# A change to a kernel

A Trainium2 kernel in raw Bass. Each change is traced through the code before it is run; then its result is given, and at the end why.

## The inputs

From the reference program:

~~~python
D_MODEL = 1024
BATCH = 1
SEQ = 512
DEPTH = 1
CHUNK = 64
SGU_BLOCK = 128
D_A = 1024
A_GROUPS = 8
A_GROUP_DIM = D_A // A_GROUPS
D_B = 1024
POOL_WINDOWS = (2, 4, 8, 16)
B_GROUPS = len(POOL_WINDOWS)
B_GROUP_DIM = D_B // B_GROUPS
D_C = 1024
CONV_WIDTH = 3
N_BRANCH = 3
SPLIT_SIZES = (D_A, D_A, D_A, D_B, D_B, D_C, D_C, D_C, D_C, N_BRANCH * D_MODEL)
N_IN = sum(SPLIT_SIZES)
SPLIT_OFFSETS = tuple(int(o) for o in np.cumsum(SPLIT_SIZES)[:-1])
RMS_EPS = 1e-6
LN_EPS = 1e-5
DEPTH_2 = 2
N_EVEN = (DEPTH_2 + 1) // 2
N_ODD = DEPTH_2 // 2
EPS = 1e-6
W_A = 1024
S5_GROUP = 16
S5_GROUPS = W_A // S5_GROUP
S5_STATE = 64
S5_DT_MIN = 1e-3
S5_DT_MAX = 1e-1
W_B = 1024
CONV_K = 31
EV_INNER = W_A + W_B
EV_IN = 2 * W_A + 3 * W_B
GLA_HEADS = 4
GLA_DV = 2048
GLA_DK = GLA_DV // 2
GLA_HK = GLA_DK // GLA_HEADS
GLA_HV = GLA_DV // GLA_HEADS
GLA_LOWRANK = 16
GLA_TAU = 16.0
GLA_CHUNK = 64
OD_IN = 2 * GLA_DK + 2 * GLA_DV + GLA_LOWRANK
_drawn_inputs = setup_inputs
def setup_inputs(seed=0):
    out = dict(first_inputs(seed))
    for name, value in second_inputs(seed + 1).items():
        if name != "x":
            out[name + "_2"] = value
    return out
def setup_inputs(seed=0):
    import zlib
    import numpy as np
    out = dict(_drawn_inputs(seed))
    spreads = {}
    factors = {'sgu_ln_g': 4.017,
     'sgu_ln_b': 8.0,
     'sgu_b': 3.22,
     'pool_b': 8.0,
     'conv_b': 8.0,
     's5_lambda_re_2': 200.0,
     's5_b_glu_2': 8.0,
     'conv_ln_b_2': 3.204,
     's5_lambda_im_2': 28.376,
     's5_log_dt_2': 30.528,
     's5_b_re_2': 38.88,
     's5_b_im_2': 39.656,
     's5_c_re_2': 39.024,
     's5_c_im_2': 38.84}
    for name, (base, spread) in spreads.items():
        noise = np.random.default_rng([zlib.crc32(name.encode()), seed]).standard_normal(out[name].shape)
        drawn = base * np.exp(spread * noise) if base else spread * noise
        out[name] = __import__('jax').numpy.asarray(drawn.astype(out[name].dtype))
    for name, factor in factors.items():
        out[name] = (out[name] * factor).astype(out[name].dtype)
    return out
~~~

## The kernel

This version passes the check below. Parts that the changes do not touch are left out, as marked.

~~~python
from contextlib import ExitStack
import numpy as np
import concourse.bass as bass
from concourse import mybir
F32 = mybir.dt.float32
F32R = mybir.dt.float32r
U32 = mybir.dt.uint32
ALU = mybir.AluOpType
ACT = mybir.ActivationFunctionType
P = 128
SEQ = 512
D = 1024
KT = D // P
TT = SEQ // P
NC = 512
RING = 4
# ... lines 17 to 20 left out
CONV_K = 31
CPAD = CONV_K - 1
# ... lines 23 to 26 left out
T4 = 4
# ... lines 28 to 48 left out
def _add(name, chunks=0, side=0, a=0, d=0, lo=None):
    JOBS.append((name, chunks, side, a, d, lo))
# ... lines 51 to 82 left out
_add("u_t.0", side=4, lo=("h", 20))
_add("u_t.1", side=4, lo=("h", 24))
_add("b_vg.0", 4, 0, 4)
_add("b_vg.1", 4, 0, 4)
_section("a_in", a=4)
for _u in range(2):
    _add(f"s5_t.{_u}", side=1, a=4)
for _i in range(4):
    _add(f"s5_z.{_i}", side=1, a=4)
_add("b_vg.2", 4, 0, 4)
_add("b_vg.3", 4, 0, 4)
_section("a_z2", a=4)
_section("b_z2", a=4)
for _i in range(2):
    _add(f"s5_y.{_i}", side=4, a=4)
for _i in range(2):
# ... lines 99 to 109 stand in the diff
NAMES = [j[0] for j in JOBS]
def _sum(column, upto):
    return sum(j[column] for j in JOBS[:upto])
def chunks_before(name):
    return _sum(1, NAMES.index(name))
# ... lines 115 to 119 left out
def act_after(name, k=0):
    i = NAMES.index(name)
    return _sum(3, i) + (k if k else JOBS[i][3])
# ... lines 123 to 127 left out
PAIRED = {chunks_before(f"b_vg.{i}") + q for i in range(4) for q in range(4)}
def transfers(n, since=0):
    return sum(2 if m in PAIRED else 1 for m in range(n % RING, n + 1, RING) if m >= since)
SUM_FROM, SUM_TO = chunks_before("a_in.0"), chunks_before("ev_b.0")
# ... lines 132 to 137 left out
def out_at(last):
    return QK_AT if last else QK_AT + 4
def head_base(h):
    return h * HEAD_CHUNKS + (N_STATIC + 4)
def loaded(h, at, last=False):
    before = 16 * transfers(N_STATIC - RING) + 32
# ... lines 144 to 149 left out
        self.eng, self.sem, self.n, self.base = eng, sem, 0, 0
# ... lines 151 to 156 left out
def three_branch_s5_gla_kernel(nc, a, out):
    ctx = ExitStack()
    with ctx:
        def sem(name):
            return ctx.enter_context(nc.semaphore(name))
# ... lines 162 to 176 left out
        WH = put("WH", "WH", [RING, 2, NC], F32R)
        WL = put("WL", "WL", [RING, 2, NC], F32R)
        HH = put("HH", "HH", [KT, SEQ], F32R)
        HL = put("HL", "HL", [KT, SEQ], F32R)
        YH = put("YH", "YH", [KT, SEQ], F32R)
        YL = put("YL", "YL", [KT, SEQ], F32R)
# ... lines 183 to 221 left out
        STAT = put("STAT", "SMALL", [4, 4], skip=272)
        BNA = put("BNA", "SMALL", [4, 2], skip=336)
        EPS = put("EPS", "SMALL", [2], skip=368)
        BNS = put("BNS", "R6", [TT, 2, 6])
        CP = put("CP", "R1", [KT, CPAD + SEQ])
        UT = put("UT", "R2", [PAIRS, NCH])
        YA = put("YA", "R2", [KT, SEQ])
# ... lines 229 to 231 left out
        X1 = put("X1", "R3", [TT, D])
# ... lines 233 to 235 left out
        XN2 = put("XN2", "R5", [TT, D])
        MU = put("MU", "R6", [SEQ])
        RS = put("RS", "R6", [SEQ])
        ONES = put("ONES", "R6", [P], skip=2048)
        GLUV = put("GLUV", "R6", [2, NC], skip=4096)
        GATEV = put("GATEV", "R4", [2, NC])
        SQ = put("SQ", "R3", [KT, SEQ])
# ... lines 243 to 251 left out
        YO2 = put("YO2", "R2", [TT, D])
# ... lines 253 to 274 left out
        OH = put("OH", "YH", [4, SEQ], F32R)
        OL = put("OL", "YH", [4, SEQ], F32R, skip=8192)
# ... lines 277 to 280 left out
        PS = ctx.enter_context(nc.psum_tensor("PS", [P, 8, NC], F32))
        def bank(name, m):
            return PS[:, 4 * (NAMES.index(name) % 2) + m, :]
# ... lines 284 to 286 left out
        d_x1 = nc.dram_tensor("d_x1", [SEQ, D], F32, kind="Internal").ap()
# ... lines 288 to 290 left out
        banks_act, banks_dve, side_done = sem("banks_act"), sem("banks_dve"), sem("side_done")
        act_seq, dve_seq, pool_seq = sem("act_seq"), sem("dve_seq"), sem("pool_seq")
        h_hi, h_lo, y_hi, y_lo = sem("h_hi"), sem("h_lo"), sem("y_hi"), sem("y_lo")
        prm_in, lam_in, c_in, b_in, sg_in, ln_in, lam_wide, bs_in = (sem(n) for n in (
            "prm_in", "lam_in", "c_in", "b_in", "sg_in", "ln_in", "lam_wide", "bs_in"))
        pw_in, x_again, frow_in, wt_in, vt_in, t6_in, x1_out, x1_in, prow0_in = (sem(n) for n in (
            "pw_in", "x_again", "frow_in", "wt_in", "vt_in", "t6_in", "x1_out", "x1_in", "prow0_in"))
# ... lines 298 to 308 left out
        sgw_masked = sem("sgw_masked")
        tmp_free = sem("tmp_free")
        ya_ready, d_ready, yb_ready, pads = sem("ya_ready"), sem("d_ready"), sem("yb_ready"), sem("pads")
        cpads = sem("cpads")
        x1_done, xn1, sq1, std1, sq2, std2 = (sem(n) for n in (
# ... lines 314 to 321 stand in the diff
        gu_in = sem("gu_in")
        e_abs, g_scan, e_q, e_ke, e_d, dec_in, qd_done, kx_done, qx_done = (sem(n) for n in (
            "e_abs", "g_scan", "e_q", "e_ke", "e_d", "dec_in", "qd_done", "kx_done", "qx_done"))
        lr_out, g_out, kt_out, sc_out, d_out, o_out, ot_out = (sem(n) for n in (
            "lr_out", "g_out", "kt_out", "sc_out", "d_out", "o_out", "ot_out"))
# ... lines 327 to 333 left out
        sq5, std5, fin, fin_out, prow1_in = sem("sq5"), sem("std5"), sem("fin"), sem("fin_out"), sem("prow1_in")
        halves_done, y2_half, yg_done = sem("halves_done"), sem("y2_half"), sem("yg_done")
        def col(name, kt, n=1):
            c = 8 * VEC[name] + kt
# ... lines 338 to 344 stand in the diff
        def correction(b, ri, q, slot):
            seg = S[:, :, FB * b:FB * b + FB, :].rearrange("p r g (s j) -> p r g s j", j=SEG_CH)
            shape = [P, FB, SEG - 1, SEG_CH - 1]
            return (FIX[:, slot], seg[:, ri, :, 1:SEG, 0:SEG_CH - 1],
                    TAB[:, q, FB * b:FB * b + FB, 0:SEG_CH - 1].unsqueeze(2).to_broadcast(shape),
                    seg[:, ri ^ q, :, 0:SEG - 1, SEG_CH - 1:SEG_CH].to_broadcast(shape),
                    ALU.subtract if (ri, q) == (0, 1) else ALU.add)
        x_d = tokens(a["x"][0])
# ... lines 353 to 355 left out
        def _(sp):
# ... lines 357 to 359 left out
            rows = [("pool_b", 1), ("pool_scale", 1), ("conv_w", 3), ("conv_b", 1), ("norm_pre_2", 2), ("s5_b_glu_2", 1),
                    ("conv_b_2", 1), ("conv_ln_g_2", 1), ("conv_ln_b_2", 1), ("conv_b_pw_2", 1)]
            r0 = 8
            for name, n in rows:
# ... lines 364 to 389 left out
            def unit(name, src, col0, cols=NC):
                for q in range(4):
                    chunk(chunks_before(name) + q, src[q * 2 * P:(q + 1) * 2 * P, col0:col0 + cols])
            def vg_unit(i):
                unit(f"b_vg.{i}", ev_in, EV_IN["b_val"] + 256 * i, D + 256)
            def section(name, src, col0, rows=D):
                n0 = chunks_before(name + ".0")
                per = rows // (2 * P)
                if n0 < RING or summed(n0 + 4) or summed(n0 - 4):
                    for u in range(2):
                        if u and n0 < RING:
                            c_tables()
                        for q in range(per):
                            chunk(n0 + u * per + q, src[q * 2 * P:(q + 1) * 2 * P, col0 + u * NC:col0 + (u + 1) * NC])
                    return
                with sp.Fori(0, 2) as u:
                    for q in range(per):
                        slot = q % RING
                        sp.wait_ge(w_lo, u * per + (n0 + q - RING + 1))
                        sp.dma_start(WR[:, slot, :, :],
                                     src[q * 2 * P:(q + 1) * 2 * P, bass.ds(u * NC + col0, NC)]
                                     .rearrange("(k p) n -> p k n", p=P)).then_inc(w_loaded[slot], 16)
# ... lines 412 to 415 left out
            for m in (d_wt[:, 0], d_wt[:, 1], d_g[:, 0], d_g[:, 1], d_tm):
                for g in range(2):
                    rows, cols = slice(64 * g, 64 * g + 64), slice(64 - 64 * g, P - 64 * g)
                    sp.dma_start(m[rows, :, cols],
                                 TMP[rows, 0, 0:64].unsqueeze(1).to_broadcast([64, PAIRS, 64])).then_inc(zeros_out, 16)
# ... lines 421 to 425 left out
            sp.wait_ge(banks_act, act_after("w_t.3"))
# ... lines 427 to 432 left out
            sp.wait_ge(side_done, side_after("sgu.1"))
# ... lines 434 to 442 left out
            sp.wait_ge(side_done, side_after("pool.1"))
# ... lines 444 to 451 left out
            sp.dma_start(tokens(d_x1), X[:, :, :]).then_inc(x1_out, 16)
# ... lines 453 to 462 left out
            sp.wait_ge(side_done, side_after("s5_z.3"))
# ... lines 464 to 472 left out
            section("b_z2", ev_in, EV_IN["b_z2"])
            unit("glu.0", a["s5_w_glu_2"][0], 0)
            sp.wait_ge(weights_used, used_after("b_z2.1"))
            vt_in_half(1)
            t6_in_half(1)
# ... lines 478 to 488 stand in the diff
            od_in, od_out = a["od_w_in_2"][0], a["od_w_out_2"][0]
            def head_chunk(n, j, pieces):
                if summed(N_STATIC - 1) and n is N_STATIC and j < RING:
                    sp.wait_ge(w_neg, n + (j - RING + 1) - SUM_FROM)
# ... lines 493 to 507 left out
            def head(h, last):
# ... lines 509 to 513 left out
                if not last:
# ... lines 515 to 517 left out
                for u in range(2):
                    for q in range(2):
                        head_chunk(n, out_at(last) + 2 * u + q,
                                   [(0, NC, od_out[bass.ds(h * HV + q * 2 * P, 2 * P), u * NC:(u + 1) * NC])])
            with sp.Fori(0, HEADS - 1) as h:
                head(h, False)
            head(HEADS - 1, True)
            sp.wait_ge(ot_out, 4 * HEADS)
# ... lines 526 to 532 stand in the diff
            seq = Order(pool, pool_seq)
            seq.inc(pool.memset(ident[:, :], 0.0))
            seq.inc(pool.memset(MJ8[:, :, :], 1.0))
            pool.memset(EPS[:, 0:1], RMS_EPS).then_inc(consts, 1)
            pool.memset(EPS[:, 1:2], LN_EPS).then_inc(consts, 1)
# ... lines 538 to 552 left out
            pool.tensor_copy(PRL[96:P, :].rearrange("r (g j q) -> r g j q", g=2, j=T4),
                             PRS[96:P, :].rearrange("r (g q) -> r g q", g=2).unsqueeze(2).to_broadcast([32, 2, T4, S5_GROUP])
# ... lines 555 to 570 left out
            pool.wait_ge(banks_act, act_after("params"))
# ... lines 572 to 705 left out
            pool.wait_ge(sq_used, KT)
            pool.wait_ge(z_norm, KT)
# ... lines 708 to 719 left out
            pool.wait_ge(xn2, 4)
            pool.memset(YO2[:, :, :], 0.0).then_inc(y2_zero, 1)
        @block.scalar
        def _(act):
# ... lines 724 to 729 left out
            def split(count=4):
                for n in range(state["chunk"], min(state["chunk"] + count, N_STATIC)):
                    act.wait_ge(w_loaded[n % RING], 16 * transfers(n))
                    if n >= RING:
                        act.wait_ge(weights_used, n - RING + 1)
                    act.activation(WH[:, n % RING, :, :], WR[:, n % RING, :, :], ACT.Copy).then_inc(w_hi, 1)
                    if summed(n):
                        act.activation(WL[:, n % RING, :, :], WR[:, n % RING, :, :], ACT.Copy, scale=-1.0).then_inc(w_neg, 1)
                state["chunk"] = min(state["chunk"] + count, N_STATIC)
            def rms_tile(x, t, junk, sq, std):
# ... lines 740 to 747 stand in the diff
                    act.activation(HH[:, kt0 + m, :], bank(job, m), ACT.Copy, scale=col(vec, kt0 + m)).then_inc(h_hi, 1)
            def hsplit(n, j0, count, value):
                for j in range(j0, j0 + count):
                    act.wait_ge(w_loaded[j % RING], value)
                    act.wait_ge(weights_used, n + (j - RING + 1))
                    act.activation(WH[:, j % RING, :, :], WR[:, j % RING, :, :], ACT.Copy).then_inc(w_hi, 1)
            def evac(job, outs, func, waits=None, inc=banks_act, **kw):
                act.wait_ge(weights_used if job in UNITS else side_done,
                            used_after(job) if job in UNITS else side_after(job))
                for m, o in enumerate(outs):
# ... lines 758 to 761 left out
                    if job.startswith("a_z2"):
                        src = src.rearrange("p (c t) -> p c t", t=T4)
                    act.activation(o, src, func, **extra).then_inc(inc, 1)
            def value_gate(i):
                evac(f"b_vg.{i}", [CP[:, 2 * i + m, CPAD:] for m in range(2)], ACT.Copy)
                via_tmp(f"b_vg.{i}", ACT.Sigmoid, GATEV, range(2, 4))
            def via_tmp(job, func, to=TMP, banks=range(4), **kw):
                act.wait_ge(weights_used, used_after(job))
                for m in banks:
# ... lines 771 to 773 left out
                    act.activation(to[:, state["hi"] % 2, :], bank(job, m), func, **extra).then_inc(banks_act, 1)
                    state["hi"] += 1
            def y_halves(ready, count, src, kts):
                for kt in kts:
                    act.wait_ge(ready, count(kt))
                    act.activation(YH[:, kt, :], src(kt), ACT.Copy).then_inc(y_hi, 1)
# ... lines 780 to 784 left out
            act.wait_ge(side_done, side_after("params"))
            for i, n in enumerate((116, 128, 120)):
                act.activation(PRM[:, 128 * i:128 * i + n], bank("params", i)[:, 0:n], ACT.Copy).then_inc(banks_act, 1)
            act.activation(LS[:, 0:3, :].rearrange("p i r -> p (i r)"), bank("params", 3)[:, 0:96], ACT.Copy).then_inc(banks_act, 1)
            act.activation(DCOL[:, :], bank("params", 3)[:, 96:P], ACT.Copy).then_inc(banks_act, 1)
            act.wait_ge(banks_act, act_after("params"))
# ... lines 791 to 804 left out
            def v_free(m):
                act.wait_ge(side_done, side_after("h_t.1"))
            split()
            evac("a_v.0", [V[:, m, 0:NC] for m in range(4)], ACT.Gelu_apprx_tanh, waits=v_free)
            split()
            evac("a_v.1", [V[:, m, NC:D] for m in range(4)], ACT.Gelu_apprx_tanh)
            act.wait_ge(side_done, side_after("c_t"))
            for i, (lags, sign) in enumerate(((GRE, 1.0), (GNI, -1.0))):
                for m in range(2):
                    for g in range(2):
                        half = slice(64 * g, 64 * g + 64)
                        src = bank("c_t", 2 * (i ^ g) + m).rearrange("p (r g q) -> p r g q", g=2, q=S5_GROUP)
                        act.activation(lags[half, 16 * m:16 * m + 16, 0, :], src[half, :, g, :], ACT.Copy, scale=sign).then_inc(banks_act, 1)
# ... lines 818 to 900 left out
            for u in range(2):
                for kt in range(4 * u, 4 * u + 4):
                    act.wait_ge(m_acc, 8 + kt + 1)
                    act.activation(HH[:, kt, :], M[:, kt, :], ACT.Copy).then_inc(h_hi, 1)
                split()
            load_sqrt()
            act.wait_ge(h_lo, 16)
# ... lines 908 to 923 left out
            for u in range(2):
# ... lines 925 to 928 left out
                for j in range(T4):
                    act.activation(AS[:, u, :, j, :], bank(f"a_in.{u}", j).rearrange("p (g q) -> p g q", q=S5_GROUP),
                                   ACT.Copy).then_inc(banks_act, 1)
# ... lines 932 to 934 left out
            for i in range(4):
                act.wait_ge(side_done, side_after(f"s5_z.{i}"))
                for m in range(4):
                    r0 = 8 * i + 4 * (m % 2)
                    act.activation(S[:, m // 2, r0:r0 + 4, 1:NCH],
                                   bank(f"s5_z.{i}", m).rearrange("p (r c) -> p r c", c=NCH)[:, :, 0:NCH - 1],
                                   ACT.Copy).then_inc(banks_act, 1)
# ... lines 942 to 947 left out
            evac("a_z2.0", [chunked(AZ[:, m, :]) for m in range(4)], ACT.Silu)
            split()
            evac("a_z2.1", [chunked(AZ[:, 4 + m, :]) for m in range(4)], ACT.Silu)
            split()
            act.wait_ge(carried, 1)
            evac("b_z2.0", [BZ[:, m, :] for m in range(4)], ACT.Silu)
            split()
            for m in range(4):
                act.wait_ge(side_done, side_after("s5_y.0", m + 1))
                act.activation(BZ[:, 4 + m, :], bank("b_z2.1", m), ACT.Silu).then_inc(banks_act, 1)
            for i in range(2):
                for m in range(4):
                    act.wait_ge(side_done, side_after(f"s5_y.{i}", m + 1) if i else side_after("s5_y.0"))
                    kt = 4 * i + m
                    dst = YT[:, :, kt * P:(kt + 1) * P].rearrange("c t (x q) -> c x t q", q=S5_GROUP)
                    act.activation(dst, bank(f"s5_y.{i}", m).rearrange("p (x t q) -> p x t q", x=8, t=T4),
                                   ACT.Gelu_apprx_tanh).then_inc(banks_act, 1)
            for i in range(2):
                for m in range(4):
                    act.wait_ge(side_done, side_after(f"y_t.{i}", m + 1))
                    act.activation(YH[:, 4 * i + m, :], bank(f"y_t.{i}", m), ACT.Copy).then_inc(y_hi, 1)
# ... lines 969 to 990 stand in the diff
                    act.activation(CP[:, kt, CPAD:], CP[:, kt, CPAD:], ACT.Silu, scale=col("ln_g2", kt),
# ... lines 992 to 1002 stand in the diff
                if u:
                    split()
                for m in range(4):
                    kt = 4 * u + m
                    act.wait_ge(banks_dve, dve_after(f"pw.{u}", m + 1))
                    act.activation(HH[:, kt, :], BZ[:, kt, :], ACT.Copy).then_inc(h_hi, 1)
            split()
            load_sqrt()
            act.wait_ge(h_lo, 40)
            w0 = 16 * transfers(N_STATIC - RING) + 32
            for t in range(TT):
                act.wait_ge(banks_dve, dve_after("ev_b.1", t + 1))
                rms_tile(YO[:, t, :], t, XN2[:, t, :], sq3, std3)
# ... lines 1016 to 1018 left out
                rms_tile(X1[:, t, :], t, XN2[:, t, :], sq4, std4)
            hsplit(N_STATIC, 1, 1, w0)
            turned("u2_t.0", 0, "norm_pre1")
            hsplit(N_STATIC, 2, 1, w0)
            turned("u2_t.1", 4, "norm_pre1")
# ... lines 1024 to 1026 left out
            act.activation(LWH[:, :, 0:LOWRANK], LWR[:, :, :], ACT.Copy).then_inc(lw_hi, 1)
            act.wait_ge(gla_consts, 1)
            act.wait_ge(lr_out, 1)
            act.activation(LR[0:LOWRANK, :], PS[0:LOWRANK, 0, :], ACT.Copy).then_inc(banks_act, 1)
            A, B = [PS[:, m, :] for m in range(4)], [PS[:, 4 + m, :] for m in range(4)]
            def qk_out(n, banks):
                act.wait_ge(weights_used, n)
                for m in range(4):
                    act.activation(QK[:, m, :], banks[m], ACT.Copy).then_inc(qk_copied, 1)
            qk_out(N_STATIC + 4, B)
            junk = [KE[:, 0, :], KE[:, 1, :], QD[:, 0, :], QD[:, 1, :]]
            def head(h, last):
# ... lines 1039 to 1047 left out
                for m in range(2):
                    seq.wait(m + 3)
                    act.activation(ET[:, m, :], ET[:, m, :], ACT.Ln, bias=1.0).then_inc(e_abs, 1)
# ... lines 1051 to 1061 left out
                for m in range(4):
                    act.activation(V2[:, m, :], A[m], ACT.Copy).then_inc(v_copied, 1)
# ... lines 1064 to 1066 left out
                for m in range(4):
                    act.activation(RR[:, m, :], B[m], ACT.Silu).then_inc(r_copied, 1)
# ... lines 1069 to 1075 left out
                for m in range(4):
                    act.wait_ge(o_out, h * 4 + (m + 1))
                    act.activation(junk[m], A[m], ACT.Square, accum_out=STAT[:, 0, m:m + 1]).then_inc(o_sq, 1)
                act.wait_ge(o_sq, h * 4 + 4)
                act.activation(STAT[:, 1, :], STAT[:, 0, :], ACT.Sqrt, scale=1.0 / HV, bias=EPS[:, 0:1]).then_inc(o_std, 1)
                if not last:
                    hsplit(n, out_at(last), 2, loaded(h, out_at(last)))
                for m in range(4):
                    act.wait_ge(o_f, h * 4 + (m + 1))
                    act.activation(OH[:, m, :], RR[:, m, :], ACT.Copy).then_inc(o_hi, 1)
# ... lines 1086 to 1091 left out
            for t in range(TT):
                for u in range(2):
# ... lines 1094 to 1096 left out
                    if u == 0:
                        act.wait_ge(sq5, 3 * t + 1)
                        act.activation(STAT[:, 1, t:t + 1], STAT[:, 0, t:t + 1], ACT.Copy, scale=1.0 / D, bias=RMS_EPS).then_inc(sq5, 1)
                act.wait_ge(sq5, 3 * t + 3)
                act.activation(STAT[:, 0, t:t + 1], STAT[:, 2, t:t + 1], ACT.Sqrt, scale=1.0 / D,
                               bias=STAT[:, 1, t:t + 1]).then_inc(std5, 1)
        @block.vector
        def _(dve):
            seq = Order(dve, dve_seq)
            state = {"chunk": 0, "via": 0}
            def split(count=4):
                for n in range(state["chunk"], min(state["chunk"] + count, N_STATIC)):
                    if summed(n):
                        continue
                    s = n % RING
                    dve.wait_ge(w_hi, n + 1)
                    dve.tensor_tensor(WL[:, s, :, :], WR[:, s, :, :], WH[:, s, :, :].bitcast(F32),
                                      ALU.subtract).then_inc(w_lo, SUM_TO - SUM_FROM + 1 if n == SUM_TO else 1)
                state["chunk"] = min(state["chunk"] + count, N_STATIC)
            def done(job):
                dve.wait_ge(weights_used if job in UNITS else side_done,
                            used_after(job) if job in UNITS else side_after(job))
# ... lines 1119 to 1126 left out
            def turned(job, kt0, vec, version):
                for m in range(4):
                    kt = kt0 + m
                    dve.wait_ge(h_hi, 8 * version + kt + 1)
                    dve.scalar_tensor_tensor(HL[:, kt, :], bank(job, m), col(vec, kt), HH[:, kt, :].bitcast(F32),
                                             ALU.mult, ALU.subtract).then_inc(h_lo, 1)
            def hsplit(n, j0, count):
                for j in range(j0, j0 + count):
                    s = j % RING
                    dve.wait_ge(w_hi, n + (j + 1))
                    dve.tensor_tensor(WL[:, s, :, :], WR[:, s, :, :], WH[:, s, :, :].bitcast(F32),
                                      ALU.subtract).then_inc(w_lo, 1)
            def y_low(version, src, kts):
                for kt in kts:
                    dve.wait_ge(y_hi, 8 * version + kt + 1)
                    dve.tensor_tensor(YL[:, kt, :], src(kt), YH[:, kt, :].bitcast(F32), ALU.subtract).then_inc(y_lo, 1)
            def h_low(version, src, kts):
# ... lines 1144 to 1149 stand in the diff
                    dve.tensor_tensor(d, d, src[:, state["via"] % 2, :], ALU.mult).then_inc(tmp_free, 1)
                    state["via"] += 1
            def gate_value(i):
                times_tmp([(f"b_vg.{i}", 2 + m, CP[:, 2 * i + m, CPAD:]) for m in range(2)], GATEV)
            for t in range(TT):
# ... lines 1155 to 1157 left out
            dve.wait_ge(banks_act, act_after("params"))
# ... lines 1159 to 1167 left out
            for t in range(TT):
                dve.wait_ge(banks_act, act_after("a_v.1", t + 1))
                for u in range(2):
                    seq.inc(dve.bn_stats(BNS[:, t, u, :], V[:, t, u * NC:(u + 1) * NC]))
                seq.wait()
                dve.bn_aggr(BNA[:, t, :], BNS[:, t, :, :]).then_inc(v_std, 1)
# ... lines 1174 to 1199 left out
            for i in range(2):
                dve.wait_ge(banks_act, act_after(f"k.{i}"))
# ... lines 1202 to 1373 left out
            def recurrence():
# ... lines 1375 to 1379 left out
                last = None
                for j in range(SEG_CH - 1):
# ... lines 1382 to 1394 left out
                    last = seq.inc(dve.tensor_tensor(nxt[:, 0:1], nxt[:, 0:1], w2[:, 1:2], ALU.add))
# ... lines 1396 to 1398 left out
                for g in range(1, SEG):
# ... lines 1400 to 1411 left out
                    last = seq.inc(dve.tensor_tensor(nxt[:, 0:1], nxt[:, 0:1], s2[:, 1:2], ALU.add))
                    yield 0.2
                seq.wait(last)
                dve.memset(BNA[:, 0, 0:1], 0.0).then_inc(carried, 1)
                used = [last, last]
                for b in range(FIX_BLOCKS):
# ... lines 1418 to 1429 left out
                    if b % 4 == 3:
                        seq.wait(used[1])
                        dve.memset(BNA[:, 0, 0:1], 0.0).then_inc(fixed, 1)
            def convolve(n):
                for kt, k, s in todo[conv["i"]:conv["i"] + n]:
                    w = PRM[:, 8 * (VEC_CONV + k) + kt:8 * (VEC_CONV + k) + kt + 1]
                    if k == 0:
                        dve.wait_ge(tmp_free, 18 + 2 * (kt // 2))
                        if kt >= 2:
                            dve.wait_ge(conv_done, kt - 1)
                        conv[s] = seq.inc(dve.tensor_scalar(TMP[:, s, :], CP[:, kt, 0:SEQ], w, col("conv_b_2", kt), ALU.mult, ALU.add))
                    else:
                        seq.wait(conv[s])
                        last = k == CONV_K - 1
                        o = dve.scalar_tensor_tensor(CP[:, kt, CPAD:] if last else TMP[:, s, :], CP[:, kt, k:k + SEQ], w,
                                                     TMP[:, s, :], ALU.mult, ALU.add)
                        if last:
                            o.then_inc(conv_done, 1)
                        else:
                            conv[s] = seq.inc(o)
                    conv["i"] += 1
# ... lines 1451 to 1454 left out
            convolve(28)
            gate_value(1)
            convolve(92)
# ... lines 1458 to 1464 left out
            convolve(58)
            for i in range(2):
                for m in range(4):
                    kt = 4 * i + m
                    dve.wait_ge(y_hi, 24 + kt + 1)
                    dve.tensor_tensor(YL[:, kt, :], bank(f"y_t.{i}", m), YH[:, kt, :].bitcast(F32), ALU.subtract).then_inc(y_lo, 1)
                    dve.tensor_tensor(YA[:, kt, :], bank(f"y_t.{i}", m), AZ[:, kt, :], ALU.mult).then_inc(banks_dve, 1)
                    convolve(i)
            dve.memset(ONES[:, :], 1.0 / D).then_inc(ones_in, 1)
            seq.wait()
# ... lines 1475 to 1496 stand in the diff
            for kt in range(KT + 2):
                if kt < KT:
                    dve.tensor_tensor(CP[:, kt, CPAD:], CP[:, kt, CPAD:], RS[:, :], ALU.mult).then_inc(z_norm, 1)
                if kt >= 2:
                    y_low(4, lambda kt: CP[:, kt, CPAD:], [kt - 2])
            for u in range(2):
                if u:
                    split()
                done(f"pw.{u}")
                if u == 0:
                    dve.wait_ge(banks_act, act_after("b_z2.1"))
                for m in range(4):
                    kt = 4 * u + m
                    dve.scalar_tensor_tensor(BZ[:, kt, :], bank(f"pw.{u}", m), col("b_pw", kt), BZ[:, kt, :],
                                             ALU.add, ALU.mult).then_inc(banks_dve, 1)
                h_low(4, lambda kt: BZ[:, kt, :], range(4 * u, 4 * u + 4))
# ... lines 1513 to 1516 left out
            dve.wait_ge(banks_act, act_after("ev_a.1"))
            done("ev_b.0")
            for t in range(TT):
                dve.tensor_tensor(YO[:, t, 0:NC], bank("ev_b.0", t), YO[:, t, 0:NC], ALU.add).then_inc(banks_dve, 1)
            split(1)
            dve.wait_ge(prow0_in, 16)
            dve.wait_ge(x1_in, 16)
            def x2_norm(t):
                dve.wait_ge(std4, t + 1)
                rstd_tile(t)
                dve.tensor_scalar(XN2[:, t, :], X1[:, t, :], STAT[:, 3, t:t + 1], None, ALU.mult).then_inc(xn2, 1)
            for t in range(TT):
                tile_done("ev_b.1", t, TT - 1)
                dve.tensor_tensor(YO[:, t, NC:D], bank("ev_b.1", t), YO[:, t, NC:D], ALU.add).then_inc(banks_dve, 1)
# ... lines 1531 to 1536 left out
                dve.tensor_tensor(X1[:, t, :], X1[:, t, :], YO[:, t, :], ALU.add).then_inc(x2_done, 1)
# ... lines 1538 to 1545 left out
            dve.tensor_tensor(LWL[:, :, 0:LOWRANK], LWR[:, :, :], LWH[:, :, 0:LOWRANK].bitcast(F32), ALU.subtract).then_inc(lw_lo, 1)
            dve.wait_ge(gla_consts, 1)
            A, B = [PS[:, m, :] for m in range(4)], [PS[:, 4 + m, :] for m in range(4)]
# ... lines 1549 to 1552 left out
            def head(h, last):
# ... lines 1554 to 1556 left out
                for m in range(2):
                    dve.wait_ge(e_abs, h * 2 + (m + 1))
                    dve.scalar_tensor_tensor(ET[:, m, :], B[m], 0.0, ET[:, m, :], ALU.min, ALU.subtract).then_inc(g_read, 1)
# ... lines 1560 to 1676 left out
        def _(pe):
            state = {"n": 0}
            def free(name):
                i = NAMES.index(name)
                if i < 2:
                    return
                prev = JOBS[i - 2]
                if _sum(3, i - 1):
                    pe.wait_ge(banks_act, _sum(3, i - 1))
                if _sum(4, i - 1):
                    pe.wait_ge(banks_dve, _sum(4, i - 1))
                if prev[5]:
                    pe.wait_ge(h_lo if prev[5][0] == "h" else y_lo, prev[5][1])
# ... lines 1690 to 1695 left out
            def unit(n0, out_banks, acts, kt_ready, rows, tok=None, slot0=0, per=4, chunks=None, bank_ready=None,
                     by_tile=False):
                if by_tile:
                    for m in range(4):
                        for q in range(4):
                            if m == 0:
                                low_ready(n0 + q)
                            for kk in range(2):
                                kt = 2 * q + kk
                                if m == 0:
                                    kt_ready(kt)
                                for i, (wi, ai) in enumerate(halves):
                                    mm = pe.matmul(out_banks[m], tok(acts(kt)[ai], m), (WH, WL)[wi][:, q, kk, :],
                                                   start=(kt == 0 and i == 0), stop=(kt == KT - 1 and i == 2))
                            if m == 3:
                                mm.then_inc(weights_used, 1)
                            elif q == 3:
                                mm.then_inc(tiles_done, 1)
                    return
                for q in chunks or range(per):
                    s = (slot0 + q) % RING
                    low_ready(n0 + q)
                    for kk in range(2):
                        kt = 2 * q + kk
                        kt_ready(kt)
                        for m in range(4):
                            if bank_ready and kt == 0:
                                bank_ready(m)
                            for i, (wi, ai) in enumerate(halves):
                                w, x = (WH, WL)[wi], acts(kt)[ai]
                                if rows:
                                    st, mv = tok(x, m), w[:, s, kk, :]
                                else:
                                    st, mv = w[:, s, kk, m * P:(m + 1) * P], x
                                mm = pe.matmul(out_banks[m], st, mv, start=(kt == 0 and i == 0), stop=(kt == 2 * per - 1 and i == 2))
                    mm.then_inc(weights_used, 1)
            def tile(x, m):
                return x[:, m * P:(m + 1) * P]
            def strided(x, m):
                return x.rearrange("p (c j) -> p j c", j=T4)[:, m, :]
            def acts_of(hi, lo):
                return lambda kt: (hi[:, kt, :], lo[:, kt, :])
            def ready(s, version):
                return lambda kt: pe.wait_ge(s, 8 * version + min(kt, 7) + 1)
            H, Y = acts_of(HH, HL), acts_of(YH, YL)
            def section(name, acts, r, rows=False, tok=tile, per=4, units=(0, 1), by_tile=False):
                for u in units:
                    job = f"{name}.{u}"
                    free(job)
                    unit(chunks_before(job), [bank(job, m) for m in range(4)], acts, r if u == 0 else (lambda kt: None),
                         rows, tok, per=per, by_tile=by_tile and u == 1)
# ... lines 1747 to 1754 left out
            def turn_tokens(job, x, s, tok=tile):
                for i in range(2):
                    free(f"{job}.{i}")
                for t in range(TT):
                    pe.wait_ge(s, t + 1)
                    for kt in range(KT):
                        mm = pe.transpose(tok(bank(f"{job}.{kt // 4}", kt % 4), t), x[:, t, kt * P:(kt + 1) * P],
                                          ident[:, :])
                        if t == TT - 1:
                            mm.then_inc(side_done, 1)
# ... lines 1765 to 1814 left out
            for i in range(2):
# ... lines 1816 to 1823 left out
                mm.then_inc(side_done, 1)
# ... lines 1825 to 1828 left out
            for i in range(2):
# ... lines 1830 to 1837 left out
                mm.then_inc(side_done, 1)
# ... lines 1839 to 1850 left out
            for u in range(2):
                pe.wait_ge(banks_act, act_after(f"a_in.{u}"))
# ... lines 1853 to 1858 left out
                mm.then_inc(side_done, 1)
            pe.wait_ge(wt_in, 32)
            for i in range(4):
                free(f"s5_z.{i}")
                pe.wait_ge(banks_act, act_after("s5_t.0" if i < 2 else "s5_t.1"))
# ... lines 1864 to 1868 left out
                mm.then_inc(side_done, 1)
            section("b_vg", H, ready(h_lo, 2), units=(2, 3))
            section("a_z2", H, ready(h_lo, 2))
            section("b_z2", H, ready(h_lo, 2))
            for i in range(2):
                free(f"s5_y.{i}")
# ... lines 1875 to 1877 left out
                for r in range(PAIRS // 2):
# ... lines 1879 to 1883 left out
                    if r % 4 == 3:
                        mm.then_inc(side_done, 1)
            for i in range(2):
                turn(f"y_t.{i}", [[(YT[:, t, (4 * i + m) * P:(4 * i + m + 1) * P],
# ... lines 1888 to 1912 stand in the diff
                 bank_ready=lambda m: pe.wait_ge(h_lo, 40 + m + 1))
            pe.wait_ge(lw_lo, 1)
            pe.wait_ge(h_lo, 48)
            for kt in range(KT):
                for i, (wi, ai) in enumerate(halves):
                    mm = pe.matmul(A[0], (LWH, LWL)[wi][:, kt, :], (HH, HL)[ai][:, kt, :],
                                   start=(kt == 0 and i == 0), stop=(kt == KT - 1 and i == 2))
            mm.then_inc(lr_out, 1)
            unit(N_STATIC, B, H, nowait, False, chunks=(3,))
            pe.wait_ge(banks_act, act_after("lr"))
# ... lines 1923 to 1929 stand in the diff
                for kt in range(4):
                    kt_ready(kt)
                    for u in range(2):
                        if kt % 2 == 0:
# ... lines 1934 to 1939 left out
            def head(h, last):
# ... lines 1941 to 1944 left out
                for m in range(2):
                    mm = pe.matmul(B[m], GU[0:LOWRANK + 1, m * P:(m + 1) * P], LR[0:LOWRANK + 1, :], start=True, stop=True)
                mm.then_inc(g_out, 1)
                pe.wait_ge(qk_copied, h * 4 + 4)
                unit(n + V_AT, A, H, nowait, True, tile, bank_ready=lambda m: pe.wait_ge(y2_add, h * 8 + (4 + m + 1)))
                pe.wait_ge(g_read, h * 2 + 2)
                unit(n + R_AT, B, H, nowait, False)
# ... lines 1952 to 1983 left out
                for t in range(1, TT):
                    pe.wait_ge(st_done, h * HST + (2 * t - 1))
                    for k in range(2):
                        mm = pe.matmul(A[t], QX[:, k, t * P:(t + 1) * P], ST[:, (t - 1) % 2, k, :],
                                       start=False, stop=(k == 1), skip_group_check=True)
                    mm.then_inc(o_out, 1)
                if not last:
                    pe.wait_ge(st_done, h * HST + HST)
                    unit(n + QK_AT, B, H, nowait, False, chunks=(0, 1))
                pe.wait_ge(on_done, h * 4 + 4)
                for m in range(4):
                    for t in range(TT):
                        mm = pe.transpose(A[m][:, t * P:(t + 1) * P], ON[:, t, m * P:(m + 1) * P], ident[:, :])
                    mm.then_inc(ot_out, 1)
                if not last:
                    unit(n + QK_AT, B, H, nowait, False, chunks=(2, 3))
                O = acts_of(OH, OL)
                o_ready = lambda kt: pe.wait_ge(o_lo, h * 4 + (kt + 1))
                free_b = None if last else lambda m: pe.wait_ge(qk_copied, h * 4 + (4 + m + 1))
                if last:
# ... lines 2004 to 2012 stand in the diff
def kernel(**inputs):
    import numpy as _np
    import concourse.bacc as _bacc
    from concourse import mybir as _mybir
# ... lines 2017 to 2027 left out
~~~

## The check

Each version is built for the chip and then run in the instruction-level simulator with its race detector on. The run must end, and the outputs must be finite and agree with the reference within bounds. A version can fail by a data race, a semaphore race, a deadlock, NaN or inf, wrong values, a read of memory that it has not written, or a refusal by the build. The simulator fills memory that was never written with NaN and refuses most reads of bytes that still belong to an earlier tile.

## Change 1, to the kernel above

~~~diff
--- before.py
+++ after.py
@@ -99,11 +99,11 @@
     _add(f"y_t.{_i}", side=4, d=4)
 _section("glu", a=4)
 _add("ev_a.0", 4, 0, 4)
-_add("mean", side=1, d=1)
+_add("moments", side=1, a=1, d=1)
 _add("ev_a.1", 4, 0, 4)
-_add("var")
 _section("pw", d=4)
 _section("ev_b", d=4)
+_add("regroup")
 _add("u2_t.0", side=4, lo=("h", 44))
 _add("u2_t.1", side=4, lo=("h", 48))
 _add("lr", a=1)
@@ -314,8 +314,8 @@
             "x1_done", "xn1", "sq1", "std1", "sq2", "std2"))
         states, conv_done = sem("states"), sem("conv_done")
         powers, carried, fixed = sem("powers"), sem("carried"), sem("fixed")
-        var_read, z_cent, z_sq, z_norm, z_act, ones_in = (sem(n) for n in (
-            "var_read", "z_cent", "z_sq", "z_norm", "z_act", "ones_in"))
+        z_cent, z_sq, z_norm, z_act, ones_in = (sem(n) for n in (
+            "z_cent", "z_sq", "z_norm", "z_act", "ones_in"))
         sq3, std3, x2_done, sq4, std4, xn2 = (sem(n) for n in ("sq3", "std3", "x2_done", "sq4", "std4", "xn2"))
         lw_in, lw_zero, lw_hi, lw_lo, gla_consts = (sem(n) for n in (
             "lw_in", "lw_zero", "lw_hi", "lw_lo", "gla_consts"))
@@ -338,7 +338,9 @@
             return PRM[:, c:c + n]
         def by_chunk(dram):
             return dram.rearrange("(c t) d -> c t d", t=T4)
-        def chunked(v):
+        def chunked(v, back=False):
+            if back:
+                return v.rearrange("p (c t) -> p t c", t=T4)
             return v.rearrange("p (t c) -> p c t", t=T4)
         def tokens(dram):
             return dram.rearrange("(t p) d -> p t d", p=P)
@@ -478,11 +480,12 @@
             unit("glu.1", a["s5_w_glu_2"][0], NC)
             ev_out = a["ev_w_out_2"][0]
             section("ev_a", ev_out[0:D, :], 0)
+            unit("pw.0", a["conv_w_pw_2"][0], 0)
             sp.wait_ge(sq_used, KT)
-            sp.dma_start(X1[:, :, :], by_chunk(d_x1)).then_inc(x1_in, 16)
+            sp.dma_start(X1[:, :, :], tokens(d_x1)).then_inc(x1_in, 16)
             sp.wait_ge(banks_dve, dve_after("y_t.1"))
             sp.dma_start(LWR[:, :, :], a["od_w_in_2"][0][:, 6 * D:6 * D + LOWRANK].rearrange("(k p) n -> p k n", p=P)).then_inc(lw_in, 16)
-            section("pw", a["conv_w_pw_2"][0], 0)
+            unit("pw.1", a["conv_w_pw_2"][0], NC)
             section("ev_b", ev_out[D:2 * D, :], 0)
             sp.wait_ge(weights_used, used_after("pw.1"))
             sp.dma_start(PROW0[:, :], a["norm_post_2"][0:1, :].broadcast_to([P, D])).then_inc(prow0_in, 16)
@@ -526,7 +529,7 @@
             sp.dma_start(PROW1[:, :], a["norm_post_2"][1:2, :].broadcast_to([P, D])).then_inc(prow1_in, 16)
             for t in range(TT):
                 sp.wait_ge(fin, t + 1)
-                sp.dma_start(by_chunk(out[0])[:, t, :], YO2[:, t, :]).then_inc(fin_out, 16)
+                sp.dma_start(tokens(out[0])[:, t, :], YO2[:, t, :]).then_inc(fin_out, 16)
             sp.wait_ge(fin_out, 16 * TT)
         @block.gpsimd
         def _(pool):
@@ -740,8 +743,8 @@
                 act.activation(junk, x, ACT.Square, accum_out=STAT[:, 0, t:t + 1]).then_inc(sq, 1)
                 act.wait_ge(sq, t + 1)
                 act.activation(STAT[:, 1, t:t + 1], STAT[:, 0, t:t + 1], ACT.Sqrt, scale=1.0 / D, bias=EPS[:, 0:1]).then_inc(std, 1)
-            def load_sqrt():
-                act.activation(BNA[:, 0, 0:1], EPS[:, 0:1], ACT.Sqrt)
+            def load_sqrt(i=0):
+                act.activation(BNA[:, i, 0:1], EPS[:, 0:1], ACT.Sqrt)
             def turned(job, kt0, vec):
                 for m in range(4):
                     act.wait_ge(side_done, side_after(job, m + 1))
@@ -969,22 +972,25 @@
             def ya_halves(kts):
                 for kt in kts:
                     act.wait_ge(tmp_free, 24 + kt + 1)
-                    act.activation(HH[:, kt, :], YA[:, kt, :], ACT.Copy).then_inc(h_hi, 1)
+                    act.activation(chunked(HH[:, kt, :], True), YA[:, kt, :].rearrange("p (t c) -> p t c", t=T4), ACT.Copy).then_inc(h_hi, 1)
             split()
             via_tmp("glu.0", ACT.Sigmoid, GLUV, bias=lambda m: col("b_glu", m))
-            split()
             ya_halves(range(4))
+            split()
             via_tmp("glu.1", ACT.Sigmoid, GLUV, bias=lambda m: col("b_glu", 4 + m))
             ya_halves(range(4, 8))
             split()
             act.wait_ge(h_lo, 32)
             evac("ev_a.0", [YO[:, m, 0:NC] for m in range(4)], ACT.Copy)
+            split(1)
             for kt in range(KT):
                 act.wait_ge(z_cent, kt + 1)
                 act.activation(SQ[:, kt, :], CP[:, kt, CPAD:], ACT.Square).then_inc(z_sq, 1)
+            load_sqrt(2)
             split(1)
             act.wait_ge(sq_used, KT)
-            act.activation(RS[:, :], bank("var", 0), ACT.Sqrt, bias=EPS[:, 0:1]).then_inc(var_read, 1)
+            act.activation(RS[:, :], bank("moments", 1), ACT.Sqrt, bias=EPS[:, 0:1]).then_inc(banks_act, 1)
+            act.activation(BNA[:, 3, 0:1], EPS[:, 0:1], ACT.Silu)
             def z_silu(kts):
                 for kt in kts:
                     act.wait_ge(z_norm, kt + 1)
@@ -992,11 +998,11 @@
                                    bias=col("ln_b2", kt)).then_inc(z_act, 1)
                     act.wait_ge(z_act, kt + 1)
                     act.activation(YH[:, kt, :], CP[:, kt, CPAD:], ACT.Copy).then_inc(y_hi, 1)
+            z_silu(range(3))
             split(1)
-            z_silu(range(4))
+            z_silu(range(3, 6))
             split(1)
-            z_silu(range(4, KT))
-            split(1)
+            z_silu(range(6, KT))
             evac("ev_a.1", [YO[:, m, NC:D] for m in range(4)], ACT.Copy)
             split()
             for u in range(2):
@@ -1144,6 +1150,11 @@
                 for kt in kts:
                     dve.wait_ge(h_hi, 8 * version + kt + 1)
                     dve.tensor_tensor(HL[:, kt, :], src(kt), HH[:, kt, :].bitcast(F32), ALU.subtract).then_inc(h_lo, 1)
+            def ya_low(kts):
+                for kt in kts:
+                    dve.wait_ge(h_hi, 24 + kt + 1)
+                    dve.tensor_tensor(HL[:, kt, :].rearrange("p (c t) -> p c t", t=T4), chunked(YA[:, kt, :]),
+                                      HH[:, kt, :].rearrange("p (c t) -> p c t", t=T4).bitcast(F32), ALU.subtract).then_inc(h_lo, 1)
             def times_tmp(dsts, src=TMP):
                 for i, (job, m, d) in enumerate(dsts):
                     dve.wait_ge(banks_act, act_after(job, m + 1))
@@ -1475,22 +1486,22 @@
             convolve(20)
             for u in range(2):
                 if u:
-                    convolve(10)
-                    h_low(3, lambda kt: YA[:, kt, :], range(4))
-                    convolve(10)
+                    convolve(2)
+                    ya_low(range(4))
+                    convolve(14)
                 dve.wait_ge(banks_dve, dve_after(f"y_t.{u}"))
                 times_tmp([(f"glu.{u}", m, YA[:, 4 * u + m, :]) for m in range(4)], GLUV)
-            h_low(3, lambda kt: YA[:, kt, :], range(4, 8))
+            ya_low(range(4, 8))
             convolve(len(todo))
             split(SUM_TO - state["chunk"])
-            done("mean")
+            done("moments")
             dve.wait_ge(conv_done, 8)
             for kt in range(KT):
-                o = dve.tensor_tensor(CP[:, kt, CPAD:], CP[:, kt, CPAD:], bank("mean", 0), ALU.subtract)
+                o = dve.tensor_tensor(CP[:, kt, CPAD:], CP[:, kt, CPAD:], bank("moments", 0), ALU.subtract)
                 o.then_inc(z_cent, 1)
             dve.wait_ge(z_cent, 8)
             dve.memset(BNA[:, 0, 0:1], 0.0).then_inc(banks_dve, 1)
-            dve.wait_ge(var_read, 1)
+            dve.wait_ge(banks_act, act_after("moments"))
             seq.inc(dve.reciprocal(RS[:, :], RS[:, :]))
             seq.wait()
             dve.wait_ge(z_sq, 8)
@@ -1888,25 +1899,33 @@
                                     lambda m=m: pe.wait_ge(banks_act, act_after(f"s5_y.{i}", m + 1))) for t in range(T4)]
                                   for m in range(4)])
             section("glu", Y, ready(y_lo, 3))
-            section("ev_a", H, ready(h_lo, 3), rows=True, units=(0,))
+            def mean(kts):
+                for kt in kts:
+                    pe.wait_ge(conv_done, kt + 1)
+                    mm = pe.matmul(bank("moments", 0), ONES[:, :], CP[:, kt, CPAD:], start=(kt == 0), stop=(kt == KT - 1))
+                if kts[-1] == KT - 1:
+                    mm.then_inc(side_done, 1)
+            def ev_a(u, chunks):
+                unit(chunks_before(f"ev_a.{u}"), [bank(f"ev_a.{u}", m) for m in range(4)], H,
+                     ready(h_lo, 3) if u == 0 else (lambda kt: None), True, tile, chunks=chunks)
+            free("ev_a.0")
+            ev_a(0, (0, 1))
             pe.wait_ge(ones_in, 1)
-            pe.wait_ge(conv_done, 8)
-            free("mean")
-            for kt in range(KT):
-                mm = pe.matmul(bank("mean", 0), ONES[:, :], CP[:, kt, CPAD:], start=(kt == 0), stop=(kt == KT - 1))
-            mm.then_inc(side_done, 1)
+            free("moments")
+            mean(range(6))
+            ev_a(0, (2, 3))
             free("ev_a.1")
-            ev_banks = [bank("ev_a.1", m) for m in range(4)]
-            unit(chunks_before("ev_a.1"), ev_banks, H, lambda kt: None, True, tile, chunks=(0,))
-            free("var")
+            ev_a(1, (0,))
+            mean(range(6, KT))
+            ev_a(1, (1,))
             for kt in range(KT):
                 pe.wait_ge(z_sq, kt + 1)
-                mm = pe.matmul(bank("var", 0), ONES[:, :], SQ[:, kt, :], start=(kt == 0), stop=(kt == KT - 1))
+                mm = pe.matmul(bank("moments", 1), ONES[:, :], SQ[:, kt, :], start=(kt == 0), stop=(kt == KT - 1))
                 mm.then_inc(sq_used, 1)
-            unit(chunks_before("ev_a.1"), ev_banks, H, lambda kt: None, True, tile, chunks=(1, 2, 3))
+            ev_a(1, (2, 3))
             section("pw", Y, ready(y_lo, 4))
-            section("ev_b", H, ready(h_lo, 4), rows=True, tok=strided, by_tile=True)
-            turn_tokens("u2_t", XN2, xn2, strided)
+            section("ev_b", H, ready(h_lo, 4), rows=True, by_tile=True)
+            turn_tokens("u2_t", XN2, xn2)
             A, B = [PS[:, m, :] for m in range(4)], [PS[:, 4 + m, :] for m in range(4)]
             nowait = lambda kt: None
             unit(N_STATIC, B, H, ready(h_lo, 5), False, chunks=(0, 1, 2),
@@ -1923,7 +1942,7 @@
             def out_by_tile(n0, acts, kt_ready):
                 def step(t, u, kt):
                     for i, (wi, ai) in enumerate(halves):
-                        mm = pe.matmul((B, A)[u][t], strided(acts(kt)[ai], t), (WH, WL)[wi][:, 2 * u + kt // 2, kt % 2, :],
+                        mm = pe.matmul((B, A)[u][t], tile(acts(kt)[ai], t), (WH, WL)[wi][:, 2 * u + kt // 2, kt % 2, :],
                                        start=(kt == 0 and i == 0), stop=(kt == 3 and i == 2))
                     if kt == 3:
                         mm.then_inc(halves_done, 1)
@@ -2004,9 +2023,9 @@
                     pe.wait_ge(st_done, h * HST + HST)
                     out_by_tile(n + out_at(last), O, o_ready)
                     return
-                unit(n + out_at(last), B, O, o_ready, True, strided, slot0=0, per=2, bank_ready=free_b)
+                unit(n + out_at(last), B, O, o_ready, True, tile, slot0=0, per=2, bank_ready=free_b)
                 pe.wait_ge(o_f, h * 4 + 4)
-                unit(n + (out_at(last) + 2), A, O, nowait, True, strided, slot0=2, per=2)
+                unit(n + (out_at(last) + 2), A, O, nowait, True, tile, slot0=2, per=2)
             with pe.Fori(0, HEADS - 1) as h:
                 head(h, False)
             head(HEADS - 1, True)
~~~

### Trace

1. The diff, in order.
 - JOBS: `mean` (side=1, d=1) becomes `moments` (side=1, a=1, d=1); `var` goes, which flips the bank parity of later jobs; `regroup` (all zero) is added after `ev_b`, which restores it.
 - Semaphore `var_read` is removed.
 - `chunked` gains `back`.
 - SP: `pw.0` loads are queued before the `sq_used` wait; X1 is loaded by `tokens`; the output is stored by `tokens`.
 - ACT: `load_sqrt(i)` writes BNA[:, i]; `ya_halves` permutes into HH; the `split` calls move; RS is read from `moments` bank 1 and increments `banks_act`; a Silu goes to BNA[:, 3]; `z_silu` is regrouped 3/3/2.
 - DVE: `ya_low` is new; the convolve counts change; the waits move to `banks_act`.
 - PE: mean and ev_a are interleaved; `strided` becomes `tile` in ev_b, u2_t and the output projections.

2. Bank parity. Let ev_a.0 have index i, after glu.0 (i-2) and glu.1 (i-1). Then moments is i+1, ev_a.1 i+2, pw.0 i+3, pw.1 i+4, ev_b.0 i+5, ev_b.1 i+6, regroup i+7, u2_t.0 i+8, u2_t.1 i+9, lr i+10. Before: mean i+1, ev_a.1 i+2, var i+3, pw.0 i+4, pw.1 i+5, ev_b.0 i+6, ev_b.1 i+7, u2_t.0 i+8. So u2_t and lr keep their parity, as the fixed A and B lists need (`A[0]` for lr, B for the N_STATIC unit). ev_a.0 and ev_a.1 share one half; moments has the other.

3. `free` for each job. It covers all jobs up to index i-2.
 - ev_a.0: through glu.0 evacuation. `free` uses prefix sums with `_sum(3, i-1)`.
 - moments: jobs up to glu.1, so ACT has read the glu.1 banks. ACT's `banks_act` increments are in job order there.
 - ev_a.1: through ev_a.0, a=4 evacuated.
 - pw.0: prefix through moments, which includes one ACT and one DVE increment.
 - pw.1: through ev_a.1, four ACT. ev_b.0: through pw.0, d=4. ev_b.1: through pw.1.
 - u2_t.0 (i+8): through regroup's predecessor ev_b.1 and ev_b.0; prev is ev_b.1 at i+6, prefix JOBS[:i+7] inclusive of ev_b.1. u2_t.1: prev is regroup; same sums. Its banks were used by ev_b.0. Covered.

4. Does the order of ACT's `banks_act` increments match the job order? The jobs run ev_a.0 (4), moments (1), ev_a.1 (4). ACT issues evac ev_a.0, RS from moments, evac ev_a.1. It matches. DVE `banks_dve`: y_t 8, then the moments memset, then pw. ev_a has d=0. It matches, and `dve_after("moments")` is reached only by that memset.

5. Does the PE write to moments bank 1 overlap anything? Bank 0 holds mean and bank 1 variance, separate banks of one half. DVE reads bank 0 while PE may write bank 1: different banks. The variance waits for `z_sq`, kt+1, which follows `z_cent`. PE writes ev_a banks in the other half. No collision.

6. Deadlock in the PE order. PE: ev_a.0 chunks 0,1; mean 0–5; chunks 2,3; ev_a.1 chunk 0; mean 6,7; chunk 1; variance; chunks 2,3. Let ev_a.0 chunks be c..c+3, ev_a.1 c+4..c+7, pw.0 c+8.. .
 - ACT `split` of chunk n needs `weights_used` n-3. ACT's calls: `split()` first, via glu.0, ya_halves(0–3), `split()`, glu.1, ya_halves(4–7), `split()`, ev_a.0 evac, split(1), SQ, split(1), RS, z_silu, split(1), z_silu, split(1), z_silu, evac ev_a.1.
 - Before the change there were three splits before ev_a.0's evac as well; the trailing calls then were 1+1+1+1 and `split()`. The new ones are 1,1,1,1, and `split()`. Totals match.
 - ACT normally runs ahead by one job: before the ev_a.0 evac the chunks split run through c+3 if the four single splits are ev_a.1's, and through c+7 if they are pw.0's. The old ones: split(1) after SQ, before the variance; old PE did chunk (0,) of ev_a.1 before var and (1,2,3) after. Old code's first split(1) sits after SQ, needs `weights_used` one further, and the RS read follows. In the old order evac ev_a.1 came after all four, so ev_a.1's chunks must be split by then. If the four singles were ev_a.1's c+4..c+7, PE would process chunk 0 of ev_a.1 only after SQ; the last `split()` after the evac would be pw.0. If ACT was one job ahead, the three splits covered up to ev_a.1 and the singles are pw.0's c+8..c+11.

7. Which case holds? The singles as pw.0: split of c+8 needs `weights_used` c+5, that is ev_a.1 chunk 0; c+9 needs c+6, chunk 1. New ACT: split(1) before SQ needs chunk 0 used; split(1) after SQ and before RS needs chunk 1, done before the variance in the new PE order; the third after z_silu(3) needs chunk 2, after the variance. Old: one split before RS, needing chunk 0 used, one chunk before var. Old PE chunk 0 before var and one split before RS match exactly this case; new has two and two. In either case the dependencies close: chunks 0 and 1 of ev_a.1 are already split in case two. In case one, c+4 and c+5 are split before RS and PE needs exactly c+4, c+5 before the variance.

8. Case one more closely: mean(6,7) follows chunk c+4, whose split on ACT precedes SQ; SQ waits `z_cent`, which needs the mean. split(1) before SQ gives c+4. PE chunk c+5 comes after the mean and its split after SQ. This closes. WL comes from DVE: `split(SUM_TO - state["chunk"])` before `done("moments")`. SUM_TO is chunks_before ev_b.0 and `summed` chunks need no DVE work, so that split only `continue`s for a_in..pw. WL comes from ACT's `w_neg` copy there, completed by Pool's `add_weights`. No DVE dependence.

9. The SP ring. pw.0 loads are issued before `sq_used >= KT`. A load of chunk n presumably waits on the ring slot's split of n-4: c+8..c+11 need c+4..c+7 to be split by ACT.
 - Case two: ACT has split c+7 before ev_a.0's evac, given `weights_used` c+4. So the loads go and X1's load waits as before. ACT's second single split, c+9, precedes RS and needs pw.0 chunk 1 loaded; under the old SP order that would have hung, and moving the loads ahead of `sq_used` cures it.
 - Case one: c+11's load would need the split of c+7, which ACT does after RS, and RS needs only PE; SP waits without holding PE. Closes.

10. Do `sq_used` and X1 still agree? X1 lies on R3, like SQ; `sq_used >= KT` precedes the load. pw.1's load follows and carries its own ring waits. Its chunk sequence is unchanged. `section` took the explicit path for pw under `summed(n0 - 4)`, whose order per unit is the same as `unit`'s. The column argument NC for u=1 agrees.

11. ev_a.0 with `chunks=(0, 1)` then `(2, 3)`: start at kt==0, stop at kt==7. The accumulation group stays open across the mean, in other banks. `first_mm` clears only its own bank by the Trainium skill page "PSUM — Partial Sum Buffer". `ev_a(0, (0,1))` passes `kt_ready` for h_lo 25..28; `(2,3)` needs 29..32.

12. h_lo against mean. PE waits conv_done 1..6 between. DVE: ya_low(0–3), convolve(14), times_tmp, ya_low(4–7), then `convolve(len(todo))`. None waits for PE past glu.1. YA's ya_low(0–3) waits h_hi 25..28, which ACT gives after tmp_free 25..28, from times_tmp for glu.0. ACT now does ya_halves before the split; those need DVE only. DVE's glu.0 times need via glu.0. In via_tmp for glu.1, ACT waits for PE glu.1, whose chunks were split earlier if ACT is a job ahead. In the old order the second `split()` stood before ya_halves(0–3), with glu.1 after both. No cycle.

13. The permutation. YA holds columns in (t c) order, token 4c+t. In ya_halves the destination `chunked(HH, True)` is "p (c t) -> p t c", source "p (t c) -> p t c": HH[4c+t]=YA[128t+c]. ya_low: HL as (p c t), YA chunked to (p c t), same. HH and HL are then in token order, so `tile` yields tokens m*128... For ev_a the old `tile` gave rows c of phase t. YO[:, t] now is tokens 128t+p. ev_b on H from BZ: conv branch is natural order, old `strided` to phases, now `tile`. X1 by tokens, consistent. u2_t old strided put phase t into natural positions; new `tile` equally. The output is natural with `tile`, and stored by tokens. d_x1 was stored with `tokens`. YO2 zero and additions are elementwise.

14. Shapes: `rearrange` before `bitcast(F32)` of a 3-D view, f32r to f32, four bytes to four bytes. A two-input tensor_tensor of [128,128,4] is ordinary. HH written through a permuted view with dtype F32R remains rounded by the engine.

15. BNA slots. BNA is [4,2], so `BNA[:, 2, 0:1]` and `[:, 3, 0:1]` exist. `load_sqrt(2)` and the Silu at slot 3 each write a column; DVE memsets BNA[:, 0, 0:1]. Were slots 2 and 3 read by DVE for a_v statistics long before? Those reads precede `carried` and later semaphores ACT waits on. The later ACT writer of slot 0 is the default `load_sqrt()` call: the DVE memset for moments at slot 0 against ACT's load_sqrt after `pw` halves, which waits banks_dve past it. Each new slot has one late writer.

16. RS. ACT writes RS from bank 1 after sq_used 8; DVE waits act_after("moments"), which counts ev_a.0's 4 plus this one. The two ACT Silu/evac steps later do not touch RS. MU and GLUV: RS is at R6 offset 2048, ONES follows its memset with `ones_in`. BNS is older. `bias=EPS[:, 0:1]` unchanged. ONES at skip=2048 on R6 overlapping MU/RS depends on the omitted `put` convention; unchanged.

17. mean(range(6)) reads CP[kt] after conv_done kt+1; the last tap writes CP[kt, CPAD:] and increments. Convolution of later kt touches other rows. Is conv_done in kt order? The k==0 wait `conv_done, kt - 1` bounds it by pairs: slots interleave two kt, and the last taps issue in order by `todo`, whose build is omitted. DVE is strict FIFO per the Trainium skill, so kt order holds if `todo` lists the even one first. With pairs, kt=4 completes as the fifth and kt=5 as the sixth, and increments by one each.
 - Would z_cent start while PE still reads CP? `done("moments")` waits side_done, incremented on the last mean matmul; matmuls complete in order.

18. TMP slots. convolve uses TMP while `tmp_free` 18+2*(kt//2) gates k==0: at most 24, before glu products. GLUV is separate. The count change moves only when steps run; `convolve(len(todo))` finishes. GLUV double buffering: via_tmp's waits are omitted and unchanged in count.

19. Weighing. The riskiest access is the pw.0 chunk that ACT splits before RS, and the SP move closes it. Parity, counts and token order all agree. The remaining doubt lies in left-out lines: any surviving use of `by_chunk`/`strided` order, and BNA ordering. The forecast is a pass.

Verdict before the run: it passes the check (chance of passing: 80 in 100).

### Result

The version passed the check. It also gave the right result on a Trainium2 chip.

## Why change 1 passed

A near version deadlocked:

~~~text
DeadlockException: Deadlock detected!
simulate(): machine quiescent with 41 timeline(s) still parked — deadlock:
  core 0 I-1004: parked on SemWait { wait: SyncWait { sync_type: semaphore, id: 155, ant_name: Some("sq_used"), wait_mode: sem_ge_imm, wait_value: Some(8), wait_reg: None }, receive_overhead_ns: 0 }
  core 0 I-11171: parked on SemWait { wait: SyncWait { sync_type: semaphore, id: 185, ant_name: Some("z_sq"), wait_mode: sem_ge_imm, wait_value: Some(1), wait_reg: None }, receive_overhead_ns: 29 }
[cut]
~~~

From that version to this one:

~~~diff
--- before.py
+++ after.py
@@ -104,4 +104,5 @@
 _section("pw", d=4)
 _section("ev_b", d=4)
+_add("regroup")
 _add("u2_t.0", side=4, lo=("h", 44))
 _add("u2_t.1", side=4, lo=("h", 48))
@@ -480,9 +481,10 @@
             ev_out = a["ev_w_out_2"][0]
             section("ev_a", ev_out[0:D, :], 0)
+            unit("pw.0", a["conv_w_pw_2"][0], 0)
             sp.wait_ge(sq_used, KT)
             sp.dma_start(X1[:, :, :], tokens(d_x1)).then_inc(x1_in, 16)
             sp.wait_ge(banks_dve, dve_after("y_t.1"))
             sp.dma_start(LWR[:, :, :], a["od_w_in_2"][0][:, 6 * D:6 * D + LOWRANK].rearrange("(k p) n -> p k n", p=P)).then_inc(lw_in, 16)
-            section("pw", a["conv_w_pw_2"][0], 0)
+            unit("pw.1", a["conv_w_pw_2"][0], NC)
             section("ev_b", ev_out[D:2 * D, :], 0)
             sp.wait_ge(weights_used, used_after("pw.1"))
~~~

The place most likely to break is ACT's first `split(1)`, now placed before the `z_sq` Squares. At that point it splits the first chunk of `pw.0`, so it waits on `w_loaded` for that chunk. PE's variance matmuls wait for `z_sq`, and `sq_used` comes from those matmuls. `unit("pw.0", a["conv_w_pw_2"][0], 0)` now stands ahead of `sp.wait_ge(sq_used, KT)`, so the load does not depend on the Squares.

In the near version, `section("pw", ...)` stood after that wait. The resulting ring is: SP waits for `sq_used`, PE for `z_sq`, ACT for the load. The message prints `sq_used` at wait value 8, which fits SP's KT (Pool waits for the same value, so the line alone does not name the engine), and `z_sq` at 1, which is PE's first variance wait, since DVE waits for 8. No Square had completed. The other differing line, `_add("regroup")`, changes only the bank halves and `free` prefixes of jobs after `ev_b.1`, which PE had not reached. The ACT party is cut from the message; that it was parked on `w_loaded` is likely.

The kernel before the change had the same SP order, but its first `split(1)` followed the Squares. PE could reach `sq_used` 8, SP could go on, and ACT then got its chunk. The rule is from the code: each queue runs its waits in order, so a load must not sit behind a wait that needs the load's consumer.

The trace in hindsight. The forecast was right. Step 9 decided it: it found that moving the `pw.0` loads ahead of `sq_used` prevents a hang.

Step 9 is false in "ACT's second single split, c+9": that split follows the Squares, so under the old SP order PE could still reach `sq_used` 8 and let SP load the chunk, as in the kernel before the change. The split that hangs is the first, c+8, which stands before the Squares, as `z_sq` at value 1 shows. Step 19 repeats the looser placement.

Step 16, "RS is at R6 offset 2048", is very likely false. Skips 272, 336 and 368 are absolute (64 and 32 bytes apart), which puts RS at 0 and ONES at 2048; the body of `put` is left out.

The near message settles the doubt of steps 6 to 9: PE had passed `ev_a(1, (1,))`, so the single splits were those of `pw.0`. Steps 9, 16, 17 and 18 leaned on left-out lines; the pass agrees with them.

To carry over. When a weight split moves ahead of work on one engine, find which chunk it then takes, and check that the queue loading that chunk does not first wait for the result of that work.
